# A change to a kernel

A Trainium2 kernel in raw Bass. Each change is traced through the code before it is run; then its result is given, and at the end why.

## The inputs

From the reference program:

~~~python
D_MODEL = 1024
BATCH = 1
SEQ = 512
DEPTH = 2
DEC_BATCH = 1
DEC_SEQ = 32
PAST_LEN = 1024
CHUNK = 64
HEAD_DIM = 64
A_HEADS = D_MODEL // 256
A_V_DIM = 2 * HEAD_DIM
A_WIDTH = A_HEADS * A_V_DIM
R_HEADS = D_MODEL // 256
R_KEY_DIM = HEAD_DIM
R_V_DIM = HEAD_DIM
R_WIDTH = R_HEADS * R_V_DIM
C_WIDTH = D_MODEL // 4
CONV_WIDTH = 31
MIX_WIDTH = A_WIDTH + R_WIDTH + C_WIDTH
_IN_COLS = [A_HEADS * 2 * HEAD_DIM, A_HEADS * 2 * HEAD_DIM, A_WIDTH,
            R_HEADS * R_KEY_DIM, R_HEADS * R_KEY_DIM, R_WIDTH, R_WIDTH, 2 * C_WIDTH]
IN_WIDTH = sum(_IN_COLS)
IN_SPLITS = [sum(_IN_COLS[:i + 1]) for i in range(len(_IN_COLS) - 1)]
N_BUCKETS = 32
MAX_DISTANCE = 128
Q_BLOCK = 128
ROPE_BASE = 10000.0
N_EXPERTS = 16
N_GROUPS = 4
EXPERTS_PER_GROUP = N_EXPERTS // N_GROUPS
TOP_K = 2
D_EXPERT = 512
PLE_DIM = 256
ALPHA = (2 * DEPTH) ** 0.25
BETA = (8 * DEPTH) ** -0.25
LN_EPS = 1e-5
NEG_INF = -1e30
kernel_name = "hybrid_streaming_encoder_step"
~~~

The reference program's inputs, by name, type and shape:

~~~text
x_prompt: float32 [1, 512, 1024]
x_sample: float32 [1, 32, 1024]
p_prompt: float32 [2, 1, 512, 256]
p_sample: float32 [2, 1, 32, 256]
cache_k: float32 [2, 1, 1024, 4, 128]
cache_v: float32 [2, 1, 1024, 4, 128]
state_ret: float32 [2, 1, 4, 64, 64]
state_conv: float32 [2, 1, 30, 256]
ln_emb_g: float32 [1024]
ln_emb_b: float32 [1024]
rel_bias: float32 [32, 4]
w_router: float32 [1024, 16]
b_router: float32 [16]
w_in: float32 [2, 1024, 3072]
lam_q1: float32 [2, 64]
lam_k1: float32 [2, 64]
lam_q2: float32 [2, 64]
lam_k2: float32 [2, 64]
subln_g: float32 [2, 128]
dw_w: float32 [2, 31, 256]
dw_b: float32 [2, 256]
conv_ln_g: float32 [2, 256]
conv_ln_b: float32 [2, 256]
w_out: float32 [2, 1024, 1024]
ln1_g: float32 [2, 1024]
ln1_b: float32 [2, 1024]
w_exp_gate: float32 [2, 16, 1024, 512]
w_exp_up: float32 [2, 16, 1024, 512]
w_exp_down: float32 [2, 16, 512, 1024]
ln2_g: float32 [2, 1024]
ln2_b: float32 [2, 1024]
w_ple_gate: float32 [2, 1024, 1024]
b_ple_gate: float32 [2, 1024]
w_ple_proj: float32 [2, 256, 1024]
~~~

## The kernel

This version passes the check below. Parts that the changes do not touch are left out, as marked.

~~~python
from contextlib import ExitStack
import numpy as np
import concourse.bass as bass
from concourse import mybir
F32 = mybir.dt.float32
I32 = mybir.dt.int32
BF16 = mybir.dt.bfloat16
ALU = mybir.AluOpType
ACT = mybir.ActivationFunctionType
X = mybir.AxisListType.X
P = 128
D = 1024
# ... lines 13 to 15 left out
TILES = 5
# ... lines 17 to 23 left out
NE = 16
# ... lines 25 to 31 left out
HALFROWS = 64
MAXTILE = (2 * TOK - NE) // HALFROWS + NE
MAXROUND = -(-MAXTILE // 2)
MINROUND = -(-(-(-2 * TOK // HALFROWS)) // 2)
# ... lines 36 to 49 left out
def span(t):
    return slice(t * P, t * P + ROWS[t])
# ... lines 52 to 57 left out
def bank_plan():
# ... lines 59 to 85 left out
    where, used = {}, [0] * 8
    n, held = 7, False
    for key in keys + late:
# ... lines 89 to 95 left out
        if key is not None:
            where[key] = (b, used[b])
# ... lines 98 to 100 left out
    return where, used
# ... lines 102 to 105 left out
BEFORE_BLOCKS = len(UNITS)
UNITS += [("pg", n, k) for n in range(2) for k in range(2)]
UNIT_AT = {u: (n % SLOTS, n // SLOTS) for n, u in enumerate(UNITS)}
SLOT_USES = len(UNITS) // SLOTS
assert len(UNITS) % SLOTS == 0
BLOCK_UNITS = [("gate", 0), ("gate", 1), ("up", 0), ("up", 1), ("down", 0), ("down", 1)]
BLOCK_SLOT = {u: (BEFORE_BLOCKS + n) % SLOTS for n, u in enumerate(BLOCK_UNITS)}
UNIT_ROOM = {u: n for n, u in enumerate(BLOCK_UNITS)}
ROOTS = ["conv"] + [("att", i) for i in range(4)] + ["ret", "samp"]
ROOTS += [("ln1", t) for t in MIX_ORDER] + [("ln2", t) for t in range(TILES)]
ROOT_AT = {k: n for n, k in enumerate(ROOTS)}
TURNS = [(rows, t) for rows in ("conv", "ret") for t in range(TILES)]
UNITS_ATT = [(i, h) for i in range(4) for h in range(H)]
# ... lines 119 to 125 stand in the diff
    large = 8 + (np.log(nf / np.float32(8)) / np.float32(np.log(16.0)) * np.float32(8)).astype(np.int32)
    bucket = np.where(rel > 0, 16, 0) + np.where(n < 8, n, np.minimum(large, 15))
    c["bucket"] = (bucket[None, :] == np.arange(32)[:, None]).astype(np.float32)
    pos = np.zeros((P, TILES))
    for t in range(TILES):
        pos[:, t] = np.arange(P) + (t * P if t < 4 else PAST)
    freq = 1.0 / (np.float32(10000.0) ** np.linspace(0.0, 1.0, 32, dtype=np.float32))
    ang = (pos.astype(np.float32)[:, :, None] * freq.astype(np.float32)).astype(np.float32)
    c["rot"] = np.stack([np.cos(ang.astype(np.float64)), np.sin(ang.astype(np.float64))], 1).astype(np.float32)
    lg = np.log1p(-np.exp2(-5.0 - np.arange(H)))
    i = np.arange(P)
    m = np.zeros((P, 2, 2, P))
    for h in range(H):
        d = i[None, :] - i[:, None]
        m[:, h % 2, h // 2, :] = np.where(d >= 0, np.exp(np.maximum(d, 0) * lg[h]), 0.0) * HD ** -0.5
    c["decay"] = m.astype(np.float32)
    r = np.zeros((P, 4, 4))
    for h in range(H):
        r[:, 0, (h % 2) * 2 + h // 2] = np.exp((i + 1) * lg[h])
        r[:, 1, h] = np.exp((P - 1 - i) * lg[h]) * HD ** -0.5
        r[:DEC, 2, h] = np.exp((DEC - 1 - i[:DEC]) * lg[h]) * HD ** -0.5
        r[HD * (h % 2):HD * (h % 2) + HD, 3, h // 2] = np.exp(P * lg[h])
        r[HD * (h % 2):HD * (h % 2) + HD, 3, 2 + h // 2] = np.exp(DEC * lg[h])
# ... lines 149 to 155 stand in the diff
    li = np.array([0.8 - 0.6 * np.exp(-0.3 * l) for l in range(DEPTH)])
    c["lam0"] = np.stack([li, 1.0 - li], 1).astype(np.float32)
    return c
def encoder_step(nc, a, o, c):
    ctx = ExitStack()
    with ctx:
        def sb(name, shape, dt=F32):
            return ctx.enter_context(nc.sbuf_tensor(name, list(shape), dt))
        def sem(name):
            return ctx.enter_context(nc.semaphore(name))
        psum = ctx.enter_context(nc.psum_tensor("psum", [P, 8, 512], F32))
        bank = [psum[:, i, :] for i in range(8)]
        ring = sb("ring", [P, SLOTS, 4, 512])
# ... lines 169 to 172 left out
        region = sb("region", [P, 23552])
        def part(at, *shape):
            n = int(np.prod(shape))
# ... lines 176 to 220 left out
        assert at <= H * TOK + 4096
        yg, at = part(H * TOK + 4096, 4, 2 * D)
        yg = yg.rearrange("p b (n d) -> p b n d", n=2)
        assert at == after_back
        wp, at = part(H * TOK + 8192, 2, D)
        prow, at = part(at, TILES, PLE)
        assert at <= after_back
        plp, at = part(after_back, TILES, D)
        lnp1, _ = part(after_back, 2, D)
        ye_at = at
        ye, at = part(at, D)
        pleT, _ = part(ye_at, 2, TOK)
# ... lines 233 to 239 stand in the diff
        hits, _ = part(512, 2 * TILES, MAXROUND)
        marks = region[:, 672:832].bitcast(BF16).rearrange("p (i n) -> p i n", i=2 * TILES)
        hot = region[:, 1536:2176].bitcast(BF16).rearrange("p (i n) -> p i n", i=2 * TILES)
        at = 2 * D
        b_rows, at = part(at, 3, 512)
        boh, at = part(at, NREL)
        relb, at = part(at, H)
        assert at <= zero_at
        zero, _ = part(zero_at, D)
        ident = sb("ident", [P, P])
# ... lines 250 to 261 stand in the diff
        lamv = sb("lamv", [P, 4, HD])
        lam0 = sb("lam0", [P, 2])
        subg = sb("subg", [P, VD])
        clnp = sb("clnp", [P, 2, CH])
        hw = sb("hw", [HD, CH])
        hwT = sb("hwT", [P, 2, HD])
        rst = sb("rst", [P, 7, 2, HD])
        tails = sb("tails", [CW - 1, 4, P])
        half = sb("half", [P, 20])
        rq = sb("rq", [P, 20])
        rr = sb("rr", [P, 20])
        cst = sb("conv_st", [P, TILES, 6])
# ... lines 274 to 283 left out
        gsel = sb("gsel", [P, 2, TILES])
        cumf = sb("cumf", [1, 2])
        ints = sb("ints", [P, 32], I32)
# ... lines 287 to 297 left out
        free = [sem(f"bank_free{i}") for i in range(8)]
# ... lines 299 to 304 left out
        consts_in = sem("consts_in")
# ... lines 306 to 319 left out
        seated = sem("seated")
# ... lines 321 to 378 left out
        rt_max = sem("router_max")
        picked = sem("picked")
        assigned = sem("assigned")
# ... lines 382 to 407 left out
        def use(key):
            return WHERE[key][0]
        def B(key):
            return bank[WHERE[key][0]]
# ... lines 412 to 423 left out
        def _(sp_):
            e = sp_
            def hold(signal, count):
                e.wait_ge(signal, count)
                e.sem_inc(sp_pass, 1)
# ... lines 429 to 458 left out
            for l in range(DEPTH):
# ... lines 460 to 467 left out
                        hold(*released(l, UNITS[n - SLOTS]))
                    if u[0] == "in":
                        src = one(w_in[:, L, u[2], :, u[1], :])
                    elif u[0] == "wo":
                        src = one(w_out[:, L, u[2], :, u[1], :])
                    elif u[0] == "pg":
                        src = one(w_pg[:, L, u[2], :, u[1], :])
                    else:
                        src = one((ck if u[0] == "ck" else cv)[:, L, u[1], :, :])
                    e.dma_start(slot(u), src).then_inc(w_full[UNIT_AT[u][0]], 16)
                for u in UNITS[:2]:
                    unit(u)
# ... lines 480 to 487 stand in the diff
                hold(ring_free, l + 1)
                e.wait_ge(hw_zero, 1)
                e.dma_start(hw[0:CW - 1, :], a["state_conv"][L, 0].rearrange("l t c -> (l t) c")).then_inc(hw_in, 16)
                e.dma_start(hw[32:32 + CW, :], a["dw_w"][L].rearrange("l t c -> (l t) c")).then_inc(hw_in, 16)
                e.dma_start(hw[HD - 1:HD, :], a["dw_b"][L]).then_inc(hw_in, 16)
                for u in UNITS[2:6]:
                    unit(u)
                for n, name in enumerate(("lam_q1", "lam_k1", "lam_q2", "lam_k2")):
                    e.dma_start(lamv[:, n, :], a[name][L].to_broadcast([P, HD])).then_inc(small_in, 16)
                e.dma_start(lam0[:], c["lam0"][L].to_broadcast([P, 2])).then_inc(small_in, 16)
                e.dma_start(subg[:], a["subln_g"][L].to_broadcast([P, VD])).then_inc(small_in, 16)
                e.dma_start(clnp[:, 0, :], a["conv_ln_g"][L].to_broadcast([P, CH])).then_inc(small_in, 16)
                e.dma_start(clnp[:, 1, :], a["conv_ln_b"][L].to_broadcast([P, CH])).then_inc(small_in, 16)
# ... lines 501 to 509 left out
                for t in range(TILES):
                    key = ("in", 2, t)
                    hold(free[use(key)], taken(l, key) + 1 + 1)
# ... lines 513 to 516 left out
                for t in range(TILES):
                    key = ("ktok", t)
                    hold(free[use(key)], taken(l, key) + 1 + 1)
# ... lines 520 to 537 left out
                def early(name, n, lane):
                    s = BLOCK_SLOT[(name, n)]
                    if lane == 0:
                        e.dma_start(ring[:, s, :, :], weights(name, n, bass.ds(l * NE, 1))).then_inc(b_full[s], 16)
                    else:
                        e.dma_start(back[:, UNIT_ROOM[(name, n)], :, :], weights(name, n, bass.ds(l * NE + NE - 1, 1))).then_inc(z_full[s], 16)
# ... lines 544 to 546 left out
                e.dma_start(lnp1[:, 0, :], a["ln1_g"][L].to_broadcast([P, D])).then_inc(ln1p_in, 16)
                e.dma_start(lnp1[:, 1, :], a["ln1_b"][L].to_broadcast([P, D])).then_inc(ln1p_in, 16)
# ... lines 549 to 576 left out
                def part_of(name, k):
                    front = bass.ds(l * NE + entry(0, k, 0, NE - 1), 1)
                    last = bass.ds(l * NE + entry(1, k, 0, NE - 1), 1)
# ... lines 580 to 599 left out
                e.dma_start(lnp[:, 0, :], a["ln2_g"][L].to_broadcast([P, D])).then_inc(ln2p_in, 16)
                e.dma_start(lnp[:, 1, :], a["ln2_b"][L].to_broadcast([P, D])).then_inc(ln2p_in, 16)
                e.dma_start(bple, a["b_ple_gate"][L].to_broadcast([P, D])).then_inc(ln2p_in, 16)
# ... lines 603 to 620 left out
        def _(pl):
# ... lines 622 to 626 left out
            pl.memset(ones[:], 1.0)
            pl.memset(hw[:], 0.0).then_inc(hw_zero, 1)
            pl.memset(zero, 0.0).then_inc(zeroed, 1)
            pl.iota(iota[:], [[1, P]], base=0, channel_multiplier=0, allow_small_or_imprecise_dtypes=True)
            pl.iota(token[:, 0, :].rearrange("p (n t) -> p n t", n=2), [[0, 2], [1, TILES]], base=0, channel_multiplier=0, allow_small_or_imprecise_dtypes=True)
            pl.iota(token[:, 1, :], [[0, 2 * TILES]], base=0, channel_multiplier=1, allow_small_or_imprecise_dtypes=True).then_inc(token_ready, 1)
# ... lines 633 to 644 left out
            with pl.Fori(0, DEPTH) as l:
# ... lines 646 to 650 left out
                pl.sem_inc(pool_pass, 1)
# ... lines 652 to 659 left out
                pl.sem_inc(pool_pass, 1)
                rows_at(slots[:, 0:1])
                pl.wait_ge(routed, l + 1)
                pl.sem_inc(pool_pass, 1)
                base = pl.value_load(ctl[0:1, 0:1], min_val=0, max_val=MAXROUND * (DEPTH - 1))
                mid = pl.value_load(ctl[0:1, 1:2], min_val=MINROUND - 1, max_val=MAXROUND - 1)
                with pl.Fori(0, mid) as k:
                    pl.wait_ge(xe_turned, base + k + 1 + 1)
                    pl.sem_inc(pool_pass, 1)
                    rows_of(k + 1)
                pl.wait_ge(y_out, 16 * (base + mid + 1) + 1)
                pl.sem_inc(pool_pass, 1)
                for t in range(TILES):
                    if t == 4:
                        root(root_no(l, ("ln2", 0)), 1)
                        pl.wait_ge(yg_used, TILES * l + 1)
                        pl.sem_inc(pool_pass, 1)
# ... lines 677 to 687 left out
        def sample_sum(pe, out, chunks, rows, weights):
            pe.sem_inc(pe_pass, 1)
            for kc in chunks:
                for c in range(4):
                    m = pe.matmul(out[DEC * c:DEC * c + DEC, 0:P], rows(kc), weights(kc)[:, c * P:(c + 1) * P], start=kc == 0, stop=kc == KC - 1)
            return m
        @block.tensor
        def _(pe):
            def room(l, key):
                b = use(key)
                pe.wait_ge(free[b], taken(l, key) + 1)
            def turned(l, key):
                pe.wait_ge(free[use(key)], taken(l, key) + 1 + 1)
            def turn_tile(l, name, ready, t):
                pe.wait_ge(ready, TILES * l + (MIX_AT[t] if name == "x1" else t) + 1)
                for s in range(2):
                    key = (name, t, s)
                    room(l, key)
                    if t == 4:
                        pe.sem_inc(pe_pass, 1)
# ... lines 708 to 718 left out
            with pe.Fori(0, DEPTH) as l:
                turn_tile(l, "x0", x_ready, 0)
                for t in range(TILES):
# ... lines 722 to 724 left out
                    room(l, key)
                    if t == 4:
                        m = sample_sum(pe, B(key), range(KC), lambda kc: xT[:, kc, SEQ:TOK], lambda kc: slot(("in", 2, kc // 4))[:, kc % 4, :])
                        m.then_inc(full[use(key)], 1)
                        break
                    for kc in range(KC):
                        u = ("in", 2, kc // 4)
                        if t == 0 and kc % 4 == 0:
                            pe.wait_ge(w_full[UNIT_AT[u][0]], 16 * (loads(l, u) + 1))
                        m = pe.matmul(B(key)[0:ROWS[t], :], xT[:, kc, span(t)], slot(u)[:, kc % 4, :], start=kc == 0, stop=kc == KC - 1)
                        if kc == KC - 1:
                            m.then_inc(full[use(key)], 1)
# ... lines 737 to 743 stand in the diff
                    m = pe.transpose(B(("hw",))[:, s * HD:(s + 1) * HD], hw[:, s * P:(s + 1) * P], ident[0:HD, 0:HD])
                m.then_inc(full[use(("hw",))], 1)
                for g in (5, 0, 1):
                    units = [("in", g, 0), ("in", g, 1)]
                    for n, b in enumerate(FEATURE_BLOCKS[g]):
                        for half in range(2):
                            room(l, ("in", g, b, half))
                        for kc in range(KC):
                            if n == 0 and kc % 4 == 0:
                                pe.wait_ge(w_full[UNIT_AT[units[kc // 4]][0]], 16 * (loads(l, units[kc // 4]) + 1))
                            w = slot(units[kc // 4])[:, kc % 4, b * P:(b + 1) * P]
                            for half in range(2):
# ... lines 756 to 783 left out
                for u in range(ATT_STEPS):
                    if u < n_att:
# ... lines 786 to 789 left out
                        for m2 in range(2):
                            r = slice(HD * m2, HD * m2 + HD)
# ... lines 792 to 834 left out
                for t in range(TILES):
# ... lines 836 to 839 left out
                    if t == 4:
                        pe.sem_inc(pe_pass, 1)
# ... lines 842 to 857 left out
                for t in range(TILES):
                    for b in range(2):
# ... lines 860 to 863 left out
                        if t == 4:
                            pe.sem_inc(pe_pass, 1)
                        for q in range(2):
                            r = slice(HD * b, HD * b + HD)
# ... lines 868 to 871 left out
                for t in range(TILES):
                    state = t if t < 4 else 5
                    for b in range(2):
                        key = ("rc", t, b)
                        room(l, key)
                        r = slice(HD * b, HD * b + HD)
                        if t == 4:
                            pe.sem_inc(pe_pass, 1)
# ... lines 880 to 885 left out
                    if t == 4:
                        pe.sem_inc(pe_pass, 1)
# ... lines 888 to 893 left out
                for h in range(H):
# ... lines 895 to 903 left out
                    hs = slice(DEC * h, DEC * h + DEC)
                    for n in range(2):
                        pe.wait_ge(ck_done[n], H * l + h + 1)
                        pe.sem_inc(pe_pass, 1)
                        for m2 in range(2):
                            r = slice(HD * m2, HD * m2 + HD)
                            pe.matmul(bank[2 * m2 + n][hs, :], qT[r, h, SEQ:TOK], kcT[r, h % 2, n * 512:(n + 1) * 512], start=True, stop=True)
                    for m2 in range(2):
                        r = slice(HD * m2, HD * m2 + HD)
# ... lines 913 to 915 left out
                for n, (rows, t) in enumerate(TURNS):
                    if rows == "ret" and t == 0:
# ... lines 918 to 922 left out
                    src = rqk if rows == "ret" else c_tok
                    if t == 4:
                        pe.sem_inc(pe_pass, 1)
# ... lines 926 to 928 left out
                def logits(t):
# ... lines 930 to 934 left out
                    pe.sem_inc(pe_pass, 1)
                    for kc in range(KC):
                        m = pe.matmul(B(key)[0:ROWS[t], NE * t:NE * t + NE], xT[:, kc, span(t)], w_rt[:, kc, :], start=kc == 0, stop=kc == KC - 1)
# ... lines 938 to 966 left out
                for h in range(H):
                    hs = slice(DEC * h, DEC * h + DEC)
# ... lines 969 to 982 left out
                def turn_prow(t):
                    key = ("pT", t)
                    room(l, key)
                    if t == 4:
                        pe.sem_inc(pe_pass, 1)
# ... lines 988 to 1009 left out
                product(3, 1)
                turn_tile(l, "x1", x1_ready, 2)
                pe.wait_ge(ple_in, 16 * 3 * (l + 1))
                for t in range(TILES):
                    turn_prow(t)
                logits(2)
                project(0)
                turn_tile(l, "x1", x1_ready, 3)
                logits(3)
                project(1)
                project(2)
                pe.wait_ge(assigned, l + 1)
# ... lines 1022 to 1030 stand in the diff
                room(l, key)
                for i in range(2 * TILES):
                    if i % TILES == 0:
                        pe.wait_ge(seated, 2 * l + i // TILES + 1)
                    m = pe.matmul(B(key)[:, 0:2 * MAXROUND], hot[:, i, :], marks[:, i, :], start=i == 0, stop=i == 2 * TILES - 1)
                m.then_inc(full[use(key)], 1)
                project(TILES - 1)
                turned(l, ("rank",))
                turned(l, ("seat",))
                turned(l, ("pp", 4, 1))
                pe.wait_ge(routed, l + 1)
                pe.sem_inc(pe_pass, 1)
                base = pe.value_load(ctl[0:1, 0:1], min_val=0, max_val=MAXROUND * (DEPTH - 1))
                mid = pe.value_load(ctl[0:1, 1:2], min_val=MINROUND - 1, max_val=MAXROUND - 1)
                front, last = slice(0, HALFROWS), slice(HALFROWS, P)
# ... lines 1046 to 1054 left out
                def into_expert(k, name, b, used, read, done):
                    pe.wait_ge(used, base + k + 1)
                    for kc in range(KC):
                        u = (name, kc // 4)
                        if kc % 4 == 0:
# ... lines 1060 to 1062 left out
                            pe.sem_inc(pe_pass, 1)
# ... lines 1064 to 1077 left out
                def down(k):
                    pe.wait_ge(hT_done, 2 * (base + k + 1))
                    pe.wait_ge(ye_done, 2 * (base + k) + 1)
                    for n in range(2):
                        u = ("down", n)
                        here(k, *u)
                        pe.sem_inc(pe_pass, 1)
# ... lines 1085 to 1122 left out
                pe.sem_inc(ring_free, 1)
        def values(sc, l, i):
# ... lines 1125 to 1128 left out
            for h in range(H):
                c = slice(h * VD, (h + 1) * VD)
# ... lines 1131 to 1142 left out
        def _(sc):
            def filled(l, key):
                sc.wait_ge(full[use(key)], taken(l, key) + 1)
            def take(l, key, dst, src, func=ACT.Copy):
                filled(l, key)
                sc.activation(dst, src, func).then_inc(free[use(key)], 1)
# ... lines 1149 to 1153 left out
            for signal in (*free, ring_free, out_k, out_c, o_done, silu_done, h_done, ye_done, y_out, gate_full, up_full, gate_read, up_read, *dn_full, xe_turned):
                sc.sem_inc(signal, 1)
# ... lines 1156 to 1161 left out
            with sc.Fori(0, DEPTH) as l:
                def values_out(t):
                    key = ("in", 2, t)
                    if t == 4:
                        filled(l, key)
                        quarters(sc, v_tok[0:DEC, 4, :], B(key)).then_inc(free[use(key)], 1)
                        return
                    take(l, key, v_tok[0:ROWS[t], t, :], B(key)[0:ROWS[t], :])
                for t in range(TILES):
                    for s in range(2):
                        key = ("x0", t, s)
                        take(l, key, xT[:, 4 * s:4 * s + 4, span(t)], quad(B(key), ROWS[t]))
# ... lines 1174 to 1183 left out
                for b in range(4):
                    for half in range(2):
                        key = ("in", 0, b, half)
                        take(l, key, qT[:, b, half * HALF:(half + 1) * HALF], B(key)[:, 0:HALF])
                for t in range(TILES):
                    key = ("ktok", t)
                    take(l, key, k_tok[0:ROWS[t], t, :], B(key)[0:ROWS[t], :])
                for t in range(TILES):
                    key = ("convT", t)
                    filled(l, key)
                    sc.activation(c_tok[0:ROWS[t], t, :], B(key)[0:ROWS[t], 0:CH], ACT.Copy).then_inc(free[use(key)], 1)
                    sc.drain()
                    sc.sem_inc(c_copied, 1)
# ... lines 1197 to 1200 left out
                for u in range(ATT_STEPS):
# ... lines 1202 to 1223 left out
                    if u >= 7 and (u - 7) % 4 == 0:
                        values(sc, l, (u - 7) // 4)
                    if u >= 10 and (u - 10) % 4 == 0:
                        rows_in((u - 10) // 4)
                values(sc, l, 3)
                for t in range(TILES):
                    key = ("rqkT", t)
                    take(l, key, rqkT[:, :, span(t)], quad(B(key), ROWS[t]))
# ... lines 1232 to 1242 left out
                for n, (rows, t) in enumerate(TURNS):
                    r, f = ROWS[t], 4 if rows == "ret" else 6
# ... lines 1245 to 1256 left out
                def sample_out(name, n):
                    key = (name, 4, n)
                    filled(l, key)
                    quarters(sc, ye[0:DEC, n * 512:(n + 1) * 512], B(key)).then_inc(free[use(key)], 1)
                    sc.drain()
                    sc.sem_inc(sample_ready, 1)
                def x1_turned(t):
                    for s in range(2):
                        key = ("x1", t, s)
                        take(l, key, xT[:, 4 * s:4 * s + 4, span(t)], quad(B(key), ROWS[t]))
                    sc.dma_start(xd[t * P:t * P + ROWS[t], :], x[0:ROWS[t], t, :]).then_inc(x1_out, 16)
                def projected(t):
                    for n in range(2):
                        key = ("pp", t, n)
                        take(l, key, plp[0:ROWS[t], PLP_AT[t], n * 512:(n + 1) * 512], B(key)[0:ROWS[t], :])
# ... lines 1272 to 1275 left out
                for t in range(TILES):
                    key = ("pT", t)
                    r = ROWS[t]
                    take(l, key, pleT[:, :, span(t)], B(key)[:, 0:2 * r].rearrange("p (s r) -> p s r", s=2))
                projected(0)
                x1_turned(MIX_ORDER[-1])
                sc.wait_ge(rt_max, l + 1)
                sc.activation(rt[:, 3, :], rt[:, 1, :], ACT.Exp).then_inc(rt_exp, 1)
# ... lines 1284 to 1286 left out
                sc.sem_inc(sc_pass, 1)
# ... lines 1288 to 1314 left out
                for t in range(TILES):
                    for s in range(2):
                        key = ("x2", t, s)
                        take(l, key, xT[:, 4 * s:4 * s + 4, span(t)], quad(B(key), ROWS[t]))
# ... lines 1319 to 1325 left out
        def _(ve):
# ... lines 1327 to 1340 left out
            def norm(number, t, ready, lnp, first=False):
                r = ROWS[t]
                ve.drain()
                for n in range(2):
                    ve.bn_stats(st[0:r, n, :], x[0:r, t, n * 512:(n + 1) * 512])
                ve.drain()
                ve.bn_aggr(mv[0:r, t, :], st[0:r, :, :].rearrange("p a b -> p (a b)"))
                ve.drain()
                ve.tensor_scalar(rq[0:r, 0:1], mv[0:r, t, 1:2], EPS, None, ALU.add).then_inc(root_ask, 1)
                ve.wait_ge(root_got, number + 1)
                if first:
                    ve.wait_ge(embp_in, 32)
                ve.scalar_tensor_tensor(x[0:r, t, :], x[0:r, t, :], mv[0:r, t, 0:1], lnp[0:r, 0, :], ALU.subtract, ALU.mult)
                ve.drain()
                ve.scalar_tensor_tensor(x[0:r, t, :], x[0:r, t, :], rr[0:r, 0:1], lnp[0:r, 1, :], ALU.mult, ALU.add).then_inc(ready, 1)
# ... lines 1356 to 1362 stand in the diff
                ve.memset(token[2 * DEC:P, :, at:at + 1], 0.0)
            ve.memset(who[:, 0, 0:1], 0.0)
            ve.memset(who[:, 1, 0:1], float(NE - 1))
            ve.memset(rst[:, 0, :, :], 0.0)
            ve.wait_ge(hw_zero, 1)
            for t in range(TILES):
                ve.wait_ge(emb_in[t], 16)
                norm(t, t, x_ready, emb_lnp, t == 0)
            ve.wait_ge(bias_in, 16 * (1 + H))
            ve.memset(bias_p[0:CHUNK, :, 512 - CHUNK:512], NEG)
            with ve.Fori(0, DEPTH) as l:
                n_att = len(UNITS_ATT)
                def free_after(m, key):
                    m.then_inc(free[use(key)], 1)
                key = ("hw",)
                filled(l, key)
                ve.tensor_copy(hwT[:], B(key)[:, 0:2 * HD].rearrange("p (s r) -> p s r", s=2)).then_inc(free[use(key)], 1)
# ... lines 1380 to 1382 left out
                for s in range(2):
                    for half in range(2):
# ... lines 1385 to 1392 left out
                        m.then_inc(free[use(key)], 1)
                        ve.sem_inc(free[use(("in", 5, 2 + s, half))], 1)
# ... lines 1395 to 1412 left out
                ve.tensor_reduce(lam[:, 0:2], lt, X, ALU.add).then_inc(lam_ask, 1)
# ... lines 1414 to 1416 left out
                ve.tensor_tensor(lam[:, 0:1], lam[:, 3:4], lam[:, 2:3], ALU.subtract)
                ve.drain()
                ve.tensor_tensor(lam[:, 0:1], lam[:, 0:1], lam0[:, 0:1], ALU.subtract)
                convolve(len(taps))
                for b in range(4):
                    for half in range(2):
                        key = ("in", 1, b, half)
                        filled(l, key)
                        ve.tensor_copy(kT[:, b, half * HALF:(half + 1) * HALF], B(key)[:, 0:HALF]).then_inc(free[use(key)], 1)
# ... lines 1426 to 1428 left out
                ve.tensor_copy(tails[:].rearrange("p a b -> p (a b)"), B(key)[0:CW - 1, :]).then_inc(free[use(key)], 1)
                ve.drain()
                ve.sem_inc(tail_done, 1)
                rtmp = region[:, conv_at + 1280:conv_at + 1792]
                def rotate(t):
# ... lines 1434 to 1437 left out
                    cos = rot[0:r, 0, t, :].unsqueeze(1).to_broadcast([r, 8, 32])
                    sin = rot[0:r, 1, t, :].unsqueeze(1).to_broadcast([r, 8, 32])
# ... lines 1440 to 1446 left out
                    ve.tensor_tensor(ov[:, :, 0, :], ov[:, :, 0, :], ta, ALU.subtract)
                    ve.tensor_tensor(ov[:, :, 1, :], ov[:, :, 1, :], tb, ALU.add).then_inc(rot_done, 1)
                    ve.drain()
                    kd = rdec[0:r, 1 if t < 4 else 2, :].unsqueeze(2).to_broadcast([r, H, HD])
# ... lines 1451 to 1454 left out
                def conv_norm(step):
# ... lines 1456 to 1458 left out
                    for t in range(TILES):
# ... lines 1460 to 1463 left out
                        elif step == 2:
                            ve.scalar_tensor_tensor(c_tok[0:r, t, :], c_tok[0:r, t, :], mv[0:r, t, 0:1], clnp[0:r, 0, :], ALU.subtract, ALU.mult)
# ... lines 1466 to 1471 left out
                def combine(w):
                    nk = (UNITS_ATT[w][0] + 1) * P
                    ve.wait_ge(p_exp, n_att * l + w + 1)
                    ve.reciprocal(pw[:, w % 3, :], psm[:, w % 3, :])
# ... lines 1476 to 1480 left out
                def norm_rows(i):
                    root_of(root_no(l, ("att", i)), sq4[:], 4, 1.0 / VD, (sq_done, 4 * l + i + 1))
                    ov = o_tok[:, i % 2, :].rearrange("p (h d) -> p h d", h=H)
                    ve.tensor_tensor(ov, ov, rr[:, 0:4].unsqueeze(2).to_broadcast([P, H, VD]), ALU.mult)
                    ve.drain()
                    ve.tensor_tensor(ov, ov, subg[:].unsqueeze(1).to_broadcast([P, H, VD]), ALU.mult).then_inc(o_done, 1)
                ve.wait_ge(y_zeroed, 16 * (MAXROUND - MINROUND))
                for u in range(n_att + 1):
                    if u < n_att:
# ... lines 1490 to 1492 left out
                        ve.scalar_tensor_tensor(pbuf[:, u % 3, :, 0:nk], psum[:, 0:2, 0:nk], HD ** -0.5,
                                                bias_p[:, h, 512 - nk:512].unsqueeze(1).to_broadcast([P, 2, nk]), ALU.mult, ALU.add).then_inc(s_used, 1)
                        ve.drain()
                        ve.tensor_reduce(nmax[:, u % 3, :], pbuf[:, u % 3, :, 0:nk], X, ALU.max, negate=True).then_inc(s_max, 1)
# ... lines 1497 to 1507 left out
                for t in range(4):
                    for q in range(2):
                        at = P * t + HD * q
                        m = ve.scalar_tensor_tensor(rst[:, t + 1, q, :], rst[:, t, q, :], rdec[:, 3, q:q + 1], B(("kv", 0))[:, at:at + HD], ALU.mult, ALU.add)
                    if t == 3:
                        m.then_inc(free[use(("kv", 0))], 1)
                    ve.drain()
                filled(l, ("kv", 1))
                for q in range(2):
                    m = ve.scalar_tensor_tensor(rst[:, 6, q, :], rst[:, 5, q, :], rdec[:, 3, 2 + q:3 + q], B(("kv", 1))[:, HD * q:HD * q + HD], ALU.mult, ALU.add)
                m.then_inc(free[use(("kv", 1))], 1)
                ve.drain()
                ve.sem_inc(r_done, 1)
                for t in range(TILES):
                    for b in range(2):
# ... lines 1523 to 1525 left out
                        ve.tensor_tensor(inner[0:r, t, 2 * b:2 * b + 2, 0:r], B(key)[0:r, 0:2 * P].rearrange("p (q i) -> p q i", q=2)[:, :, 0:r],
                                         decay[0:r, b, :, 0:r], ALU.mult).then_inc(free[use(key)], 1)
                    ve.drain()
                    ve.sem_inc(inner_done, 1)
                for t in range(TILES):
                    r = ROWS[t]
                    ov = rqk[0:r, t, 0:CH].rearrange("p (q b d) -> p q b d", q=2, b=2)
                    for b in range(2):
                        key = ("rc", t, b)
                        filled(l, key)
                        qd = rdec[0:r, 0, 2 * b:2 * b + 2].unsqueeze(2).to_broadcast([r, 2, HD])
                        ve.tensor_tensor(ov[:, :, b, :], B(key)[0:r, 0:2 * HD].rearrange("p (q d) -> p q d", q=2), qd, ALU.mult).then_inc(free[use(key)], 1)
# ... lines 1538 to 1540 left out
                    ve.tensor_tensor(rqk[0:r, t, 0:CH], rqk[0:r, t, 0:CH], B(key)[0:r, 0:CH], ALU.add).then_inc(free[use(key)], 1)
# ... lines 1542 to 1544 left out
                    ve.tensor_reduce(ss[0:r, t, :], rqk[0:r, t, CH:512].rearrange("p (h d) -> p h d", h=H), X, ALU.add)
                root_of(root_no(l, "ret"), ss[:].rearrange("p t h -> p (t h)"), 20, 1.0 / HD)
                ve.wait_ge(rg_done, l + 1)
                for t in range(TILES):
                    r = ROWS[t]
                    oh = rqk[0:r, t, 0:CH].rearrange("p (h d) -> p h d", h=H)
                    ve.tensor_tensor(oh, oh, rr[0:r, 4 * t:4 * t + 4].unsqueeze(2).to_broadcast([r, H, HD]), ALU.mult)
# ... lines 1552 to 1559 left out
                ve.tensor_reduce(nmax[:, 0, :], sp, X, ALU.max, negate=True).then_inc(ss_max, 1)
                ve.wait_ge(ss_exp, l + 1)
                ve.reciprocal(pw[:, 0, :], psm[:, 0, :])
# ... lines 1563 to 1574 left out
                ve.tensor_reduce(sq4[:, 0:1], so[:, 1, :], X, ALU.add)
# ... lines 1576 to 1578 left out
                for t in MIX_ORDER:
                    r = ROWS[t]
                    for n in range(2):
# ... lines 1582 to 1588 left out
                        ve.scalar_tensor_tensor(xs, xs, ALPHA, B(key)[0:r, :], ALU.mult, ALU.add).then_inc(free[use(key)], 1)
                    norm(root_no(l, ("ln1", t)), t, x1_ready, lnp1)
                ve.wait_ge(ple_in, 16 * 3 * (l + 1))
                def R(i, a=0, b=80):
                    return rt[:, i, a:b]
                def by(ap, n):
                    return ap.rearrange("p (g e) -> p g e", e=n)
                def over(ap, n):
                    return ap.unsqueeze(2).to_broadcast([ap.shape[0], ap.shape[1], n])
                def tt(out, p, q, op):
                    m = ve.tensor_tensor(out, p, q, op)
                    ve.drain()
                    return m
# ... lines 1602 to 1659 stand in the diff
                ve.tensor_copy(R(18, 16, 32), ints[:, 0:NE])
                ve.drain()
                ve.tensor_tensor_scan(R(18, 48, 64), ones[:, 0:NE], R(18, 16, 32), 0.0, ALU.mult, ALU.add)
                ve.drain()
# ... lines 1664 to 1677 stand in the diff
                ve.drain()
                ve.tensor_scalar(ints[:, 10:20], ints[:, 0:10], 6, None, ALU.arith_shift_right)
                ve.tensor_scalar(ints[:, 20:30], ints[:, 0:10], HALFROWS - 1, None, ALU.bitwise_and)
                ve.drain()
                ve.tensor_copy(tile_of, ints[:, 10:20])
                ve.tensor_copy(row_of, ints[:, 20:30])
                ve.drain()
                ve.tensor_scalar(back_of, tile_of, -1.0, R(12, 40, 41), ALU.mult, ALU.add)
                ve.drain()
                ve.tensor_tensor(lane_of, tile_of, back_of, ALU.is_gt)
                ve.tensor_tensor(round_of, tile_of, back_of, ALU.min)
                ve.drain()
                ve.scalar_tensor_tensor(row_of, lane_of, float(HALFROWS), row_of, ALU.mult, ALU.add)
                ve.tensor_tensor(hits, iota[:, 0:MAXROUND].unsqueeze(1).to_broadcast([P, 2 * TILES, MAXROUND]), over(round_of, MAXROUND), ALU.is_equal)
                ve.drain()
# ... lines 1693 to 1707 stand in the diff
                ve.drain()
                ve.tensor_scalar(ints[0:1, 30:31], ints[0:1, 30:31], 1, None, ALU.arith_shift_right)
                ve.drain()
                ve.tensor_copy(cumf[0:1, 1:2], ints[0:1, 30:31])
                seat = rt[0:1, 9, 0:2 * MAXROUND].rearrange("p (a b) -> p a b", a=2)
                ve.tensor_copy(seat[:, 0, :], rounds[:, 0, :])
                ve.drain()
                ve.tensor_scalar(seat[:, 1, :], rounds[:, 1, :], tiles, cumf[0:1, 1:2], ALU.add, ALU.max)
                ve.drain()
                bb = region[0:1, 0:2 * MAXROUND * NE].rearrange("p (a b) -> p a b", b=NE)
                tt(bb, over(rt[0:1, 9, 0:2 * MAXROUND], NE), rt[0:1, 18, 48:64].unsqueeze(1).to_broadcast([1, 2 * MAXROUND, NE]), ALU.is_ge)
                red(rt[0:1, 23, 0:2 * MAXROUND], bb, ALU.add)
                ve.tensor_scalar(who[:, :, 1:1 + MAXROUND], rt[0:1, 23, 0:2 * MAXROUND].rearrange("p (a b) -> p a b", a=2), float(NE - 1), None, ALU.min)
# ... lines 1721 to 1729 left out
                ve.sem_inc(ve_pass, 1)
# ... lines 1731 to 1758 left out
                def gate_add(t):
                    r = ROWS[t]
                    ve.drain()
                    for n in range(2):
                        key = ("pg", t, n)
                        c = slice(n * 512, (n + 1) * 512)
# ... lines 1765 to 1771 left out
                        ve.sem_inc(pg_sum, 1)
                        if t < 4:
                            ve.sem_inc(free[use(key)], 1)
                    for n in range(2):
                        c = slice(n * 512, (n + 1) * 512)
# ... lines 1777 to 1781 left out
                for t in range(TILES):
                    r = ROWS[t]
                    b = t % 4
                    for n in range(2):
                        ve.wait_ge(yg_full[b][n], 16 * (l * (2 if b == 0 else 1) + t // 4 + 1))
                        m = ve.scalar_tensor_tensor(x[0:r, t, :], yg[0:r, b, n, :], gsel[0:r, n, t:t + 1], x[0:r, t, :], ALU.mult, ALU.add)
# ... lines 1788 to 1795 left out
_INS = ["x_prompt", "x_sample", "p_prompt", "p_sample", "cache_k", "cache_v", "state_ret", "state_conv",
        "ln_emb_g", "ln_emb_b", "rel_bias", "w_router", "b_router", "w_in", "lam_q1", "lam_k1", "lam_q2", "lam_k2",
# ... lines 1798 to 1804 left out
def kernel(**inputs):
# ... lines 1806 to 1810 left out
    arrays, ins, outs, consts = {}, {}, {}, {}
    for name in _INS:
        v = _np.ascontiguousarray(inputs[name])
        arrays[f"in_{name}_dram"] = v
        ins[name] = nc.dram_tensor(f"in_{name}_dram", v.shape, _mybir.dt.from_np(v.dtype), kind="ExternalInput").ap()
    for name, v in constants().items():
        v = _np.ascontiguousarray(v)
        arrays[f"const_{name}_dram"] = v
        consts[name] = nc.dram_tensor(f"const_{name}_dram", v.shape, _mybir.dt.from_np(v.dtype), kind="ExternalInput").ap()
    for name, shape in _OUTS:
        outs[name] = nc.dram_tensor(f"out_{name}_dram", shape, _mybir.dt.float32, kind="ExternalOutput").ap()
    encoder_step(nc, ins, outs, consts)
    r = _run(nc, [arrays], core_ids=[0])
    return tuple(r.results[0][f"out_{name}_dram"] for name, _ in _OUTS)
~~~

## The check

Each version is built for the chip and then run in the instruction-level simulator with its race detector on. The run must end, and the outputs must be finite and agree with the reference within bounds. A version can fail by a data race, a semaphore race, a deadlock, NaN or inf, wrong values, a read of memory that it has not written, or a refusal by the build. The simulator fills memory that was never written with NaN and refuses most reads of bytes that still belong to an earlier tile.

## Change 1, to the kernel above

~~~diff
--- before.py
+++ after.py
@@ -119,7 +119,6 @@
 def constants():
     c = {}
     c["ident"] = np.eye(P, dtype=np.float32)
-    c["before"] = np.triu(np.ones((P, P)), 1).astype(np.float32)
     rel = np.arange(NREL) - REL0
     n = np.abs(rel)
     nf = np.maximum(n, 1).astype(np.float32)
@@ -149,7 +148,7 @@
     c["rdec"] = r.astype(np.float32)
     r = np.arange(MAXROUND)
     c["rounds"] = np.stack([r, -1 - r])[None].astype(np.float32)
-    c["first"] = np.broadcast_to(np.array([4, 3, 2, 1.0]), (P, 4)).astype(np.float32)
+    c["tie"] = np.broadcast_to(np.where(np.arange(4)[None, :] < np.arange(4)[:, None], 0.0, 1e-30).reshape(16), (P, 16)).astype(np.float32)
     v = np.ones((P, TILES))
     v[DEC:, 4] = 0
     c["valid"] = v.astype(np.float32)
@@ -233,7 +232,7 @@
         at = ye_at + 2 * TOK
         rt, at = part(at, 24, 80)
         assert at <= 23552, at
-        before_tile = rt[:, 19:21, :].rearrange("p a b -> p (a b)")[:, 0:NE * (TILES + 1)]
+        chosen = rt[:, 0, 0:NE * TILES // 2].bitcast(BF16)
         flat = xT[:].rearrange("p c t -> p (c t)")
         xe = flat[:, 0:D]
         xeT = flat[:, D:2 * D].rearrange("p (c r) -> p c r", c=KC)
@@ -250,12 +249,14 @@
         iota = sb("iota", [P, P])
         token = sb("token", [P, 2, 2 * TILES])
         rounds = sb("rounds", [1, 2, MAXROUND])
-        before = sb("before", [P, P])
+        before = sb("before", [P, P], BF16)
+        all_one = sb("all_one", [P, P], BF16)
+        iota_row = sb("iota_row", [P, P], BF16)
         ones = sb("ones", [P, P])
         rot = sb("rot", [P, 2, TILES, 32])
         decay = sb("decay", [P, 2, 2, P])
         rdec = sb("rdec", [P, 4, 4])
-        first = sb("first", [P, 4])
+        tie = sb("tie", [P, 16])
         valid = sb("valid", [P, TILES])
         w_rt = sb("w_rt", [P, KC, NE])
         b_rt = sb("b_rt", [P, NE])
@@ -480,8 +481,8 @@
                 if l == 0:
                     for t in range(1, TILES):
                         embed(t)
-                    consts = [(rot[:], c["rot"]), (before[:], c["before"]), (decay[:], c["decay"]), (rdec[:], c["rdec"]),
-                              (first[:], c["first"]), (valid[:], c["valid"]), (rounds[:], c["rounds"]), (w_rt[:], a["w_router"].rearrange("(c p) e -> p c e", p=P)),
+                    consts = [(rot[:], c["rot"]), (decay[:], c["decay"]), (rdec[:], c["rdec"]),
+                              (tie[:], c["tie"]), (valid[:], c["valid"]), (rounds[:], c["rounds"]), (w_rt[:], a["w_router"].rearrange("(c p) e -> p c e", p=P)),
                               (b_rt[:], a["b_router"].partition_broadcast(P))]
                     for dst, src in consts:
                         e.dma_start(dst, src).then_inc(consts_in, 16)
@@ -737,7 +738,7 @@
                         elif kc == 5 and t + 1 < TILES:
                             turn_tile(l, "x0", x_ready, t + 1)
                 pe.wait_ge(hw_in, 48 * (l + 1))
-                pe.wait_ge(consts_in, 16 * 9)
+                pe.wait_ge(consts_in, 16 * 8)
                 room(l, ("hw",))
                 pe.sem_inc(pe_pass, 1)
                 for s in range(2):
@@ -1022,9 +1023,10 @@
                 key = ("rank",)
                 room(l, key)
                 n = NE * TILES
-                pe.matmul(B(key)[:, 0:n], before[:], rt[:, 0, :], start=True, stop=False)
-                pe.matmul(B(key)[:, 0:n], ones[:], before_tile[:, 0:n], start=False, stop=True)
-                m = pe.matmul(B(key)[:, n:n + NE], ones[:], before_tile[:, n:n + NE], start=True, stop=True)
+                for d in range(1, TILES + 1):
+                    pe.matmul(B(key)[:, NE * d:n + NE], all_one[:], chosen[:, 0:n + NE - NE * d], start=d == 1, stop=False)
+                pe.matmul(B(key)[:, NE:n], before[:], chosen[:, NE:n], start=False, stop=True)
+                m = pe.matmul(B(key)[:, 0:NE], before[:], chosen[:, 0:NE], start=True, stop=True)
                 m.then_inc(full[use(key)], 1)
                 project(3)
                 key = ("seat",)
@@ -1356,7 +1358,10 @@
             ve.memset(ss[:], 1.0)
             ve.memset(mv[:], 1.0)
             ve.memset(cumf[:], 0.0)
+            ve.memset(all_one[:], 1.0)
             ve.wait_ge(token_ready, 1)
+            ve.tensor_copy(iota_row[:], iota[:])
+            ve.tensor_scalar(before[:], iota[:], token[:, 1, 0:1], None, ALU.is_gt)
             for n in range(2):
                 at = TILES * n + TILES - 1
                 ve.memset(token[DEC:2 * DEC, :, at:at + 1], 0.0)
@@ -1602,58 +1607,40 @@
                 def red(out, p, op):
                     ve.tensor_reduce(out, p, X, op)
                     ve.drain()
-                def one_hot(values, best, cand, top, out, n):
-                    tt(by(cand, 4), by(values, 4), over(best, 4), ALU.is_equal)
-                    tt(by(cand, 4), by(cand, 4), first[:].unsqueeze(1).to_broadcast([P, n, 4]), ALU.mult)
-                    red(top, by(cand, 4), ALU.max)
-                    tt(by(out, 4), by(cand, 4), over(top, 4), ALU.is_equal)
+                def ahead(values, out, work, n):
+                    work = work.rearrange("p (g j i) -> p g j i", j=4, i=4)
+                    tt(work, by(values, 4).unsqueeze(2).to_broadcast([P, n, 4, 4]), by(values, 4).unsqueeze(3).to_broadcast([P, n, 4, 4]), ALU.subtract)
+                    tt(work, work, tie[:].rearrange("p (j i) -> p j i", i=4).unsqueeze(1).to_broadcast([P, n, 4, 4]), ALU.is_ge)
+                    red(by(out, 4), work, ALU.add)
+                def rows(i, n):
+                    return rt[:, i:i + n, :].rearrange("p a b -> p (a b)")
+                def take(out, n, group):
+                    return ve.scalar_tensor_tensor(by(out, 4), by(R(9), 4), n, over(group, 4), ALU.is_lt if n == 1.5 else ALU.is_equal, ALU.mult)
                 ve.memset(R(1, 64, 80), 0.0)
                 ve.drain()
                 key = ("logit",)
                 filled(l, key)
                 ve.tensor_tensor(by(R(1, 0, 64), NE), by(B(key)[:, 0:64], NE), b_rt[:].unsqueeze(1).to_broadcast([P, 4, NE]), ALU.add)
                 ve.tensor_tensor(rt[0:DEC, 1, 64:80], B(key)[0:DEC, 64:80], b_rt[0:DEC, :], ALU.add).then_inc(free[use(key)], 1)
-                ve.memset(before_tile[:, 0:NE], 0.0)
-                ve.drain()
-                red(R(2, 0, 5), by(R(1), NE), ALU.max)
-                ve.tensor_tensor(by(R(1), NE), by(R(1), NE), over(R(2, 0, 5), NE), ALU.subtract).then_inc(rt_max, 1)
+                ve.drain()
+                red(R(22, 0, 5), by(R(1), NE), ALU.max)
+                ve.tensor_tensor(by(R(2), NE), by(R(1), NE), over(R(22, 0, 5), NE), ALU.subtract).then_inc(rt_max, 1)
+                ahead(R(1), R(9), rows(5, 4), 20)
                 ve.wait_ge(rt_exp, l + 1)
-                red(R(2, 5, 10), by(R(3), NE), ALU.add)
-                ve.reciprocal(R(2, 10, 15), R(2, 5, 10))
-                ve.drain()
-                tt(by(R(4), NE), by(R(3), NE), over(R(2, 10, 15), NE), ALU.mult)
-                red(R(5, 0, 20), by(R(4), 4), ALU.max)
-                one_hot(R(4), R(5, 0, 20), R(6), R(5, 20, 40), R(7), 20)
-                ve.scalar_tensor_tensor(R(8), R(7), -4.0, R(4), ALU.mult, ALU.add)
-                ve.drain()
-                red(R(5, 40, 60), by(R(8), 4), ALU.max)
-                one_hot(R(8), R(5, 40, 60), R(9), R(5, 60, 80), R(10), 20)
-                tt(R(11, 0, 20), R(5, 0, 20), R(5, 40, 60), ALU.add)
-                red(R(12, 0, 5), by(R(11, 0, 20), 4), ALU.max)
-                one_hot(R(11, 0, 20), R(12, 0, 5), R(11, 20, 40), R(12, 5, 10), R(13, 0, 20), 5)
-                tt(by(R(13, 20, 40), 4), by(R(13, 0, 20), 4), over(valid[:], 4), ALU.mult)
-                tt(by(R(14), 4), by(R(7), 4), over(R(13, 20, 40), 4), ALU.mult)
-                tt(by(R(15), 4), by(R(10), 4), over(R(13, 20, 40), 4), ALU.mult)
-                tt(R(0), R(14), R(15), ALU.add)
-                for t in range(TILES):
-                    m = ve.tensor_tensor(before_tile[:, NE * (t + 1):NE * (t + 2)], before_tile[:, NE * t:NE * (t + 1)], R(0, NE * t, NE * (t + 1)), ALU.add)
-                    if t < TILES - 1:
-                        ve.drain()
-                m.then_inc(assigned, 1)
-                ve.tensor_tensor(R(16, 0, 20), R(5, 0, 20), R(13, 0, 20), ALU.mult)
-                tt(R(16, 20, 40), R(5, 40, 60), R(13, 0, 20), ALU.mult)
-                red(R(12, 10, 20), by(R(16, 0, 40), 4), ALU.add)
-                tt(R(12, 20, 25), R(12, 10, 15), R(12, 15, 20), ALU.add)
-                ve.reciprocal(R(12, 25, 30), R(12, 20, 25))
-                ve.drain()
-                for n in range(2):
-                    ve.tensor_tensor(gsel[:, n, :], R(12, 10 + 5 * n, 15 + 5 * n), R(12, 25, 30), ALU.mult)
+                ve.scalar_tensor_tensor(R(10), R(9), 1.5, R(3), ALU.is_lt, ALU.mult)
+                ve.drain()
+                red(R(11, 0, 20), by(R(10), 4), ALU.add)
+                ahead(R(11, 0, 20), R(11, 20, 40), R(4), 5)
+                ve.scalar_tensor_tensor(by(R(13, 0, 20), 4), by(R(11, 20, 40), 4), 0.0, over(valid[:], 4), ALU.is_equal, ALU.mult)
+                ve.drain()
+                take(chosen, 1.5, R(13, 0, 20)).then_inc(assigned, 1)
+                take(R(14), 0.0, R(13, 0, 20))
+                take(R(15), 1.0, R(13, 0, 20))
+                ve.drain()
+                tt(rt[:, 5:7, :], rt[:, 14:16, :], R(3).unsqueeze(1).to_broadcast([P, 2, 80]), ALU.mult)
                 key = ("rank",)
                 filled(l, key)
-                ve.tensor_copy(R(17), B(key)[:, 0:80])
-                ve.tensor_copy(R(18, 0, 16), B(key)[:, 80:96]).then_inc(free[use(key)], 1)
-                ve.drain()
-                ve.tensor_scalar(ints[:, 0:NE], R(18, 0, 16), float(HALFROWS - 1), None, ALU.add)
+                ve.tensor_scalar(ints[:, 0:NE], B(key)[:, 80:96], float(HALFROWS - 1), None, ALU.add)
                 ve.drain()
                 ve.tensor_scalar(ints[:, 0:NE], ints[:, 0:NE], 6, None, ALU.arith_shift_right)
                 ve.drain()
@@ -1664,14 +1651,10 @@
                 ve.tensor_tensor(R(18, 32, 48), R(18, 48, 64), R(18, 16, 32), ALU.subtract)
                 ve.tensor_scalar(R(12, 40, 41), R(18, 63, 64), -1.0, None, ALU.add)
                 ve.drain()
-                ve.scalar_tensor_tensor(by(R(17), NE), R(18, 32, 48).unsqueeze(1).to_broadcast([P, TILES, NE]), float(HALFROWS), by(R(17), NE), ALU.mult, ALU.add)
-                ve.drain()
-                for n in range(2):
-                    ve.tensor_tensor(R(22 + n), R(14 + n), R(17), ALU.mult)
-                ve.drain()
-                for n in range(2):
-                    ve.tensor_reduce(R(12, 30 + TILES * n, 30 + TILES * (n + 1)), by(R(22 + n), NE), X, ALU.add)
-                ve.drain()
+                ve.scalar_tensor_tensor(by(R(17), NE), R(18, 32, 48).unsqueeze(1).to_broadcast([P, TILES, NE]), float(HALFROWS), by(B(key)[:, 0:80], NE), ALU.mult, ALU.add).then_inc(free[use(key)], 1)
+                ve.drain()
+                tt(rt[:, 22:24, :], rt[:, 14:16, :], R(17).unsqueeze(1).to_broadcast([P, 2, 80]), ALU.mult)
+                red(R(12, 30, 40), by(rows(22, 2), NE), ALU.add)
                 tile_of, back_of = R(16, 0, 10), R(16, 10, 20)
                 round_of, lane_of, row_of = R(16, 20, 30), R(16, 30, 40), R(16, 40, 50)
                 ve.tensor_copy(ints[:, 0:10], R(12, 30, 40))
@@ -1693,15 +1676,19 @@
                 for n in range(2):
                     ve.tensor_tensor(marks[:, :, n * MAXROUND:(n + 1) * MAXROUND], hits, over(token[:, n, :], MAXROUND), ALU.mult)
                 for n in range(2):
-                    h = slice(TILES * n, TILES * (n + 1))
-                    ve.tensor_tensor(hot[:, h, :], iota[:].unsqueeze(1).to_broadcast([P, TILES, P]), over(row_of[:, h], P), ALU.is_equal)
-                    ve.drain()
-                    ve.sem_inc(seated, 1)
+                    for i in range(TILES * n, TILES * (n + 1)):
+                        m = ve.tensor_scalar(hot[:, i, :], iota_row[:], row_of[:, i:i + 1], None, ALU.is_equal)
+                    m.then_inc(seated, 1)
+                red(R(12, 10, 20), by(rows(5, 2), NE), ALU.add)
+                ve.scalar_tensor_tensor(R(12, 20, 25), R(12, 10, 15), 1e-30, R(12, 15, 20), ALU.max, ALU.add)
+                ve.drain()
+                ve.reciprocal(R(12, 25, 30), R(12, 20, 25))
                 key = ("seat",)
                 filled(l, key)
                 ve.tensor_copy(R(1, 0, 2 * MAXROUND), B(key)[:, 0:2 * MAXROUND]).then_inc(free[use(key)], 1)
                 ve.drain()
                 ve.scalar_tensor_tensor(slots[:], R(1, 0, MAXROUND), float(P), R(1, MAXROUND, 2 * MAXROUND), ALU.mult, ALU.add).then_inc(picked, 1)
+                ve.tensor_tensor(gsel[:], R(12, 10, 20).rearrange("p (n t) -> p n t", n=2), R(12, 25, 30).unsqueeze(1).to_broadcast([P, 2, TILES]), ALU.mult)
                 ve.scalar_tensor_tensor(idx[:].rearrange("p n t -> p (n t)"), round_of, float(P), row_of, ALU.mult, ALU.add)
                 tiles = rt[0:1, 18, 63:64]
                 ve.tensor_scalar(ints[0:1, 30:31], tiles, 1.0, None, ALU.add)
~~~

### Trace

1. The hunks, in the diff's order.
   - Constants: `before` goes and `first` becomes `tie` [P,16].
   - `before_tile` (rt rows 19 and 20) goes. `chosen` is rt row 0, columns 0:40, viewed as 80 bf16.
   - SBUF: `before` becomes bf16; `all_one`, `iota_row` and `tie` are new.
   - Constant DMA list, and the PE wait `16 * 9` becomes `16 * 8`.
   - PE rank matmuls are rewritten in the ("rank",) bank.
   - VectorE setup builds `all_one`, `iota_row` and `before`.
   - Router: new ranking through `ahead` and `take`, rt rows 0 to 15, `assigned`.
   - Rank read straight from PSUM, with a later `free`.
   - `hot` by `tensor_scalar`, `seated` on an instruction, `gsel` moved.

2. DMA count. The list is rot, decay, rdec, tie, valid, rounds, w_rt, b_rt: 8 entries, 128 increments. The printed wait asks for 128. VectorE reads `tie` and `valid` after `filled(l, ("hw",))`, which PE signals only after that wait. The loop in `kernel` declares whatever `constants()` returns, so `tie` exists. Closed.

3. Who writes `before`? `ve.tensor_scalar(before[:], iota[:], token[:, 1, 0:1], None, ALU.is_gt)` follows `wait_ge(token_ready, 1)`. iota holds column m and token[:,1,0] holds partition k, so before[k,m] = 1 for m > k, the same as triu(1). The later token memsets touch columns 4 and 9 only. Numbers up to 127 are exact in bf16 `iota_row`. PE first reads `before` and `all_one` behind `assigned`, after many VectorE drains. Written in time.

4. Space. `before` shrinks by 256 bytes a partition, two new tiles add 512 and `tie` adds 48 over `first`: 304 bytes net. The total cannot be formed from the printed lines; growth is small.

5. Rank matmuls, n = 80.
   - d=1 writes columns 16:96 from chosen 0:80 with start.
   - d=3 adds into 48:96 from chosen 0:48.
   - d=5 adds into 80:96 from chosen 0:16.
   - Block t therefore holds the column totals of blocks 0..t-1, and block 5 holds all five.
   - The `before` matmul adds the in-tile prefix to 16:80, and the last writes 0:16.
   
   Both operands are bf16, output fp32, and counts are exact.

6. Does the final `start=True` on 0:16 spoil 16:96? The Trainium skill's PSUM page says such a matmul clears bits of the whole bank, not data, and nothing accumulates there afterwards. Columns 80:96 never receive `stop=True`; the same page says that flag has no observable effect. The numbers hold. A simulator complaint about an unclosed group is not supported by any printed line, yet remains a small risk.

7. Router input. VectorE now puts logit minus max in R(2), while ScalarE still runs `sc.activation(rt[:, 3, :], rt[:, 1, :], ACT.Exp)`. Is that a fault? R(1) holds raw logits, completed before `red` and its drain, and `rt_max` comes later. VectorE only reads R(1) in `ahead` meanwhile, so there is no race. R(3) = exp(logit), a positive factor away from the former value in each token. Gates are ratios and group comparison is scale free. Normalised inputs give moderate logits unless the router weights are large, so overflow is unlikely. Unused columns 64:80 beyond DEC are zero by memset.

8. `ahead(R(1), R(9), rows(5, 4), 20)`: work is 4*80 = 320 = 20*4*4. Element [j,i] = v_i - v_j. `tie` is 0 for i<j and 1e-30 otherwise, so equal values favour the lower index and i=j gives 0. The reduction gives ranks 0..3. Each operand has three free dimensions. Rows 5..8 do not meet ScalarE's rows 1 and 3. For groups, `R(4)` has 80 = 5*16 elements and R(11,0,20) is (tile, group). Rank 0 times `valid` gives one group per token.

9. `take(chosen, 1.5, ...)` selects ranks 0 and 1 in the chosen group. Output is [P,20,4] in bf16, over 160 bytes of row 0. Its inputs were drained, and `assigned` is attached to the writing instruction. R(14) and R(15) take ranks 0 and 1, then a drain, then rt[:,5:7] multiplies both by R(3). The old work in rows 5..8 is finished. The selection matches the former first and second one-hots.

10. Rank evacuation. `ints[:, 0:NE]` reads B[:,80:96]; the later `scalar_tensor_tensor` reads B[:,0:80] and raises `free`. `key` still names ("rank",) there, and only one input is in PSUM. Could PE need the bank sooner? VectorE waits for no PE signal between `filled` and that increment, so any PE `room` wait is satisfied. The first read precedes the second in FIFO order with drains between. No cycle.

11. Positions. rt[:,22:24] = rows 14:16 times R(17); `red` to R(12,30,40) orders as n*5+t, matching the two former reductions. R(22,0,5), the max, is dead by then. R(12,40,41) is disjoint.

12. `hot`: ten `tensor_scalar` calls with fp32 [P,1] scalars from row_of, after drains. For n=0 the increment sits on i=4, for n=1 on i=9. PE waits 2l+1 and 2l+2. Does it cover `marks` and hot[0..3], now that the drain before `seated` is gone? The skill's VectorE page says the next op does not start until the pipe of the previous one empties, and the PSUM page makes the queue strict FIFO with engine-attached updates firing on completion. The last op's completion thus follows its predecessors'. This also holds for layer 1, where PE waits 3 and 4.

13. Gates. `red(R(12, 10, 20), ...)` sums rows 5 and 6 and drains. The denominator is max(first,1e-30)+second. Invalid rows give 0 * 1e30 = 0, finite. The reciprocal is drained before `gsel`, because the drain after the seat copy lies between. `gsel[:]` [P,2,5] matches its operands and is read later in the ye sum, well after drains. R(1) is overwritten by the seat copy only after `rt_exp` was waited for.

14. Weighing: counts, shapes, hazards and values all close. The riskiest new access is PE's read of `marks` and `hot` behind the attached `seated`, closed by `m.then_inc(seated, 1)` on an in-order engine. Smaller residues are columns 80:96 without `stop=True` and the unsubtracted exp. A pass is expected.

Verdict before the run: it passes the check (chance of passing: 83 in 100).

### Result

The version passed the check. It also gave the right result on a Trainium2 chip.

## Why change 1 passed

A near version produced NaN or inf:

~~~text
NonfiniteError: region has 192 nonfinite elements, 15%
~~~

From that version to this one:

~~~diff
--- before.py
+++ after.py
@@ -1681,5 +1681,6 @@
                     m.then_inc(seated, 1)
                 red(R(12, 10, 20), by(rows(5, 2), NE), ALU.add)
-                tt(R(12, 20, 25), R(12, 10, 15), R(12, 15, 20), ALU.add)
+                ve.scalar_tensor_tensor(R(12, 20, 25), R(12, 10, 15), 1e-30, R(12, 15, 20), ALU.max, ALU.add)
+                ve.drain()
                 ve.reciprocal(R(12, 25, 30), R(12, 20, 25))
                 key = ("seat",)
~~~

The change moves the padding mask. The old `R(16, 0, 20)` products used `R(13, 0, 20)` before `valid` was applied, so padded tokens still had a positive gate sum. Now `R(13, 0, 20)` is already multiplied by `valid`, and `v[DEC:, 4] = 0` zeroes partitions 32 to 127 of the last tile. There `take` writes zeros to `R(14)` and `R(15)`, and both sums in `R(12, 10, 20)` are 0.

The near version added them and took `ve.reciprocal(R(12, 25, 30), R(12, 20, 25))`: 1/0 is inf. The message fits: 96 padded rows give 96 infs in [128, 5], and the broadcast of that `region` slice to [128, 2, 5] for `gsel` shows 192 of 1280, which is 15%. The reader is therefore likely the `gsel` multiply; the message does not name it.

The passing line `ve.scalar_tensor_tensor(R(12, 20, 25), R(12, 10, 15), 1e-30, R(12, 15, 20), ALU.max, ALU.add)` makes the denominator 1e-30, its reciprocal about 1e30, and the gate 0 * 1e30 = 0. For real tokens the first gate term is an exponential far above 1e-30, so the floor changes nothing. The rule comes from the code's arithmetic and the check's ban on inf on the way.

The trace in hindsight. Step 13 decided it: it found the zero sums on invalid rows and the 1e-30 floor, though step 14 ranked the `seated` read as riskier. Step 13's "read later in the ye sum" is false: `gsel` is read in the sum over `yg`; `ye` is another buffer. Step 12's "the next op does not start until the pipe of the previous one empties" leaves out the same page's warning that an op which is not held starts earlier and that this gap is no data-visibility fence. The strict queue order and completion updates it also cites carry the step. The pass, on simulator and chip, settles for these inputs the doubts about columns 80:96 without `stop=True` and about the unsubtracted `ACT.Exp`. Step 4's total rested on left-out lines.

To carry over. When a validity mask is moved ahead of a normalising sum, work out the denominator on the masked rows: an all-zero sum makes the reciprocal inf even where the rows are never used.
